# A change to a kernel

A Trainium2 kernel in raw Bass. Each change is traced through the code before it is run; then its result is given, and at the end why.

## The inputs

From the reference program:

~~~python
D_MODEL = 1024
BATCH = 1
SEQ = 512
DEPTH = 1
CTX_LEN = 256
GRID_W = 64
CHUNK = 64
EPS = 1e-6
GLA_HEADS = 4
GLA_DK = 64
GLA_DV = 128
GLA_INNER = GLA_HEADS * GLA_DV
GLA_RANK = 16
GLA_GATE_NORM = 16.0
SSD_HEADS = 8
SSD_P = 64
SSD_N = 64
SSD_GROUPS = 2
SSD_INNER = SSD_HEADS * SSD_P
SSD_CONV_DIM = SSD_INNER + 2 * SSD_GROUPS * SSD_N
CONV_K = 3
D_MIX = GLA_INNER + SSD_INNER
D_FF = -(-8 * D_MODEL // (3 * 256)) * 256
PROJ_SIZES = (GLA_HEADS * GLA_DK, GLA_HEADS * GLA_DK, GLA_INNER, GLA_INNER, 2 * GLA_RANK,
              SSD_INNER, SSD_CONV_DIM, 2 * SSD_HEADS)
D_IN_PROJ = sum(PROJ_SIZES)
PROJ_SPLITS = tuple(int(s) for s in np.cumsum(PROJ_SIZES)[:-1])
DEPTH_2 = 2
N_BRANCH = 4
BRANCH_WIDTH = 256
HEAD_DIM = 64
N_HEADS = BRANCH_WIDTH // HEAD_DIM
MLA_Q_RANK = 256
MLA_KV_RANK = 128
MLA_NOPE_DIM = 64
MLA_ROPE_DIM = 32
MLA_V_DIM = BRANCH_WIDTH // N_HEADS
ROPE_BASE = 10000.0
CONV_CH = BRANCH_WIDTH
CONV_WIDTH = 31
FORGET_BIAS_INIT = 3.0
TOP_K = 2
def setup_inputs(seed=0):
    out = dict(first_inputs(seed))
    for name, value in second_inputs(seed + 1).items():
        if name != "x":
            out[name + "_2"] = value
    return out
def setup_inputs(seed=0):
    import zlib
    import numpy as np
    out = dict(_drawn_inputs(seed))
    spreads = {}
    factors = {'conv_b': 4.02,
     'gla_bg_f': 2.769,
     'gla_bg_b': 2.969,
     'b_gate_2': 8.0,
     'b_forget_2': 56.232,
     'mla_q_norm_2': 8.0,
     'mla_kv_norm_2': 8.0,
     'conv_b_2': 6.546,
     'conv_ln_g_2': 7.291,
     'conv_ln_b_2': 8.0,
     'b_router_group_2': 4.623,
     'b_router_expert_2': 6.121}
    for name, (base, spread) in spreads.items():
        noise = np.random.default_rng([zlib.crc32(name.encode()), seed]).standard_normal(out[name].shape)
        drawn = base * np.exp(spread * noise) if base else spread * noise
        out[name] = jnp.asarray(drawn.astype(out[name].dtype))
    for name, factor in factors.items():
        out[name] = (out[name] * factor).astype(out[name].dtype)
    return out
~~~

## The kernel

This version passes the check below. Parts that the changes do not touch are left out, as marked.

~~~python
from contextlib import ExitStack, contextmanager
import numpy as np
import concourse.bass as bass
from concourse import mybir
F32 = mybir.dt.float32
F32R = mybir.dt.float32r
I32 = mybir.dt.int32
U32 = mybir.dt.uint32
ALU = mybir.AluOpType
ACT = mybir.ActivationFunctionType
AX = mybir.AxisListType
P = 128
D = 1024
KD = D // P
LAT, CTX = 512, 256
LT, CT = LAT // P, CTX // P
NT = LT + CT
# ... lines 18 to 32 left out
H2 = 4
# ... lines 34 to 36 left out
CW = 31
NE, EF = 32, 256
GROUPS, PER_GROUP = 4, 8
CAP = 80
OVER = (2 * LAT - 1) // CAP
# ... lines 42 to 47 stand in the diff
A_CHUNKS = 12 + 6 + 2 + 11 + 11
B_CHUNKS = 5 + 1 + 8 + 2 + 2 * NE
def build(nc, t):
    with ExitStack() as ctx:
# ... lines 52 to 57 left out
        def S(name):
            table = ring_sems if name in RING else layer_sems if inside["now"] else block_sems
            if name not in table:
                spare = [s for n, s in block_sems.items() if n not in taken] if table is layer_sems else []
                if spare:
                    n = next(n for n in block_sems if n not in taken)
                    taken.add(n)
                    table[name] = block_sems[n]
                else:
                    table[name] = ctx.enter_context(nc.semaphore(name if table is not layer_sems else "layer_" + name))
            return table[name]
# ... lines 69 to 75 left out
        ps = ctx.enter_context(nc.psum_tensor("banks", [P, 8, HB], F32))
# ... lines 77 to 85 left out
        ident = sb("ident", [P, P])
        u_le = sb("u_le", [P, P])
        u_ge = sb("u_ge", [P, P])
        u_lt = sb("u_lt", [P, P])
        n_ge = sb("n_ge", [P, P])
        ones = sb("ones", [P, P])
# ... lines 92 to 94 left out
        eps_b = sb("eps_b", [P, 1])
        one_c = sb("one_c", [P, 1])
# ... lines 97 to 115 left out
        def rendezvous(eng, name):
            passed[name] = passed.get(name, 0) + 1
            eng.drain().then_inc(S("stage_done"), 1)
            eng.wait_ge(S("stage_done"), 4 * passed[name])
        def mm(out, pairs):
            pairs = list(pairs)
            for i, (l, r) in enumerate(pairs):
                last = nc.tensor.matmul(out, l, r, start=(i == 0), stop=(i == len(pairs) - 1))
            return last
# ... lines 125 to 151 left out
        def split_hi(act, n, q, it, s):
# ... lines 153 to 155 left out
            nc.scalar.activation(hi_unit(s[1]), unit_of(ring, n, q), ACT.Copy).then_inc(S("unit_hi"), 1)
# ... lines 157 to 159 left out
        def parts_hi(act, name, hi, src):
            for h, x in zip(hi, src):
                nc.scalar.activation(h, x, ACT.Copy).then_inc(S(name + "_hi"), 1)
# ... lines 163 to 177 left out
        def A(at, *shape):
            return cut(at, *shape)[0]
# ... lines 180 to 198 left out
        dt_sp = A(15360, NT, 16)
        dt_a = A(15456, NT, 16)
        a_neg = A(15552, 16)
# ... lines 202 to 207 left out
        sp_t1 = A(23700, 512)
# ... lines 209 to 283 left out
        def mod_act(act):
# ... lines 285 to 293 left out
            nc.scalar.activation(c_silu, ps[:, 5, 0:16].rearrange("p (r k) -> p k r", r=2), ACT.Silu).then_inc(S("cond_silu"), 1)
            act.wait_ge(S("x_in"), 32)
            rms_act(act, "pre", pre_rows, sq_junk)
        def mod_pe(pe):
            pe.sem_inc(S("chunk_free"), SLOTS)
            pe.wait_ge(S("cond_in"), 48)
            nc.tensor.transpose(ps[:, 5, 0:64], mod_tmp[0:64, :], ident[0:64, 0:64]).then_inc(S("cond_acc"), 1)
            pe.wait_ge(S("cond_silu"), 1)
            def rows(n, it):
                landed(pe, N_MOD + n, it)
                mm(ps[0:2, n % 4, :], [(c_silu[:, k, :], slot(N_MOD + n)[:, k, :]) for k in range(KD)]).then_inc(S("mod_acc"), 1)
# ... lines 305 to 314 left out
            nc.tensor.transpose(ps[:, 7, 64:118], convw_tmp[0:54, :], ident[0:54, 0:54]).then_inc(S("cols_acc"), 1)
# ... lines 316 to 325 left out
        def mod_dve(dve):
# ... lines 327 to 331 left out
            dve.sem_inc(S("mod_col"), 2)
# ... lines 333 to 336 left out
            def columns(n, it):
                dve.wait_ge(S("mod_turn"), it * SLOTS + (n + 1))
                at = bass.ds(it * (4 * SLOTS) + 4 * n, 4)
                V.tensor_tensor(by_cond[:, at, :], ps[:, 4 + n % 2, 0:8].rearrange("p (c r) -> p c r", r=2),
                                bias_c[:, at][:, :, None].to_broadcast([P, 4, 2]), ALU.add).then_inc(S("mod_col"), 1)
# ... lines 342 to 365 left out
        def rms_act(act, name, rows, junk):
# ... lines 367 to 370 left out
            nc.scalar.activation(stat[:, 8:8 + n], stat[:, 0:n], ACT.Sqrt, bias=eps_a[:, :], scale=1.0 / D).then_inc(S(name + "_rms"), 1)
# ... lines 372 to 399 left out
        def modulated(chunk):
            def write(k, t0, w, src):
                r = 48 if t0 >= LT else 0
                return nc.scalar.activation(hT[:, k, t0 * P:t0 * P + w], src, ACT.Identity,
                                            scale=cols[:, r + 8 * (chunk + 1) + k:r + 8 * (chunk + 1) + k + 1],
                                            bias=cols[:, r + 8 * chunk + k:r + 8 * chunk + k + 1])
# ... lines 406 to 412 left out
        tok_of = lambda i: slice(i * P, (i + 1) * P)
# ... lines 414 to 425 left out
        def proj_pe(pe):
# ... lines 427 to 438 left out
            for c, k0 in col_jobs:
                next_chunk(c)
                for s0, sw in strips:
                    mm(ps[:, bank(), 0:sw], [(slot(N_IN + c)[:, k, k0 * P:(k0 + 1) * P], hT[:, k, s0:s0 + sw]) for k in range(KD)]).then_inc(S("proj_acc"), 1)
                    g += 1
            w = slot(N_IN + 1)
            for d in range(2):
                for s0, sw in strips:
                    mm(ps[0:GR, bank(), 0:sw], [(w[:, k, 272 + GR * d:272 + GR * (d + 1)], hT[:, k, s0:s0 + sw]) for k in range(KD)]).then_inc(S("proj_acc"), 1)
                    g += 1
            pe.wait_ge(S("gate_in"), 8 * 16)
            for i in range(NT):
                mm(ps[:, bank(), 0:16], [(hT[:, k, tok_of(i)], w[:, k, 256:272]) for k in range(KD)]
                   + [(ones[0:1, :], dt_b[0:1, :])]).then_inc(S("proj_acc"), 1)
                g += 1
            gate_inputs = g
            for r, (c, i, c0, wd) in enumerate(row_jobs):
                next_chunk(c)
                mm(ps[:, bank(), 0:wd], [(hT[:, k, tok_of(i)], slot(N_IN + c)[:, k, c0:c0 + wd]) for k in range(KD)]).then_inc(S("proj_acc"), 1)
# ... lines 458 to 465 left out
                for d in range(2):
                    last = mm(ps[:, 4 + j % 2, 256 * d:256 * (d + 1)],
                              [(lr_t[0:GR + 1, d, tok_of(j)], gate_w[0:GR + 1, d, :])])
                last.then_inc(S("logit_acc"), 1)
        def proj_act(act):
            A_ = nc.scalar.activation
            for d, n in enumerate(("f", "b")):
                act.dma_start(gate_w[0:GR, d, :], t["gla_wg_" + n][0]).then_inc(S("gate_in"), 16)
                act.dma_start(gate_w[GR:GR + 1, d, :], t["gla_bg_" + n]).then_inc(S("gate_in"), 16)
                act.dma_start(dt_b[0:1, SH * d:SH * (d + 1)], t["dt_bias_" + n]).then_inc(S("gate_in"), 16)
# ... lines 476 to 481 stand in the diff
                act.wait_ge(S("proj_acc"), g + 1)
# ... lines 483 to 489 left out
                for s0, sw in strips:
                    copy(lr_t[0:GR, d, s0:s0 + sw], lambda b: b[0:GR, 0:sw])
# ... lines 492 to 498 stand in the diff
                    act.wait_ge(S("logit_acc"), j + 1)
                    if j:
                        act.wait_ge(S("logit_free"), j)
                    A_(sp_t1, ps[:, 4 + j % 2, :], ACT.Abs)
                    act.drain()
# ... lines 504 to 518 stand in the diff
                A_(xbc[:, k, LAT:LAT + CTX], conv_ctx[k], ACT.Silu, bias=gains_c[:, 16 + k:17 + k])
        def proj_pool(pool):
# ... lines 521 to 523 left out
        def proj_dve(dve):
# ... lines 525 to 548 left out
            flat = dt_sp.rearrange("p a b -> p (a b)")
            dve.wait_ge(S("dt_log"), 1)
            V.tensor_scalar(sp_t2[:, 0:96], sp_t1[:, 0:96], 1.0, None, ALU.add)
# ... lines 552 to 554 left out
            V.reciprocal(sp_t2[:, 0:96], sp_t2[:, 0:96])
            dve.drain()
            V.tensor_tensor(sp_t2[:, 0:96], sp_t2[:, 0:96], sp_t1[:, 0:96], ALU.mult)
            V.tensor_tensor(sp_t2[:, 96:192], sp_t1[:, 0:96], sp_t1[:, 0:96], ALU.mult)
            dve.drain()
            V.tensor_tensor(sp_t2[:, 0:96], sp_t2[:, 0:96], sp_t1[:, 96:192], ALU.mult)
            V.tensor_tensor(sp_t2[:, 96:192], sp_t1[:, 0:96], sp_t2[:, 96:192], ALU.subtract)
# ... lines 562 to 569 left out
        def ssd_prep_pe(pe):
            for i in range(NT):
# ... lines 572 to 576 left out
                nc.tensor.transpose(ps[:, b + 1, 0:P], xbc[:, 4, tok_of(i)], ident[:, :]).then_inc(S("xb_acc"), 1)
# ... lines 578 to 584 left out
        def ssd_prep_act(act):
            A_ = nc.scalar.activation
            for i in range(NT):
# ... lines 588 to 590 left out
                A_(xb_tok[:, i, 512:640], ps[:, b + 1, 0:P], ACT.Copy).then_inc(S("xb_free"), 1)
            for i in range(LT):
                act.wait_ge(S("sc_acc"), i + 1)
                A_(s_sc[:, i, :, :], ps[:, 4 + i % 2, 0:256].rearrange("p (a b) -> p a b", a=SG), ACT.Copy).then_inc(S("sc_free"), 1)
# ... lines 595 to 603 left out
        def scan_pe(pe):
            m = 0
            for n, (d, i) in enumerate(SCAN):
# ... lines 607 to 622 left out
                mm(ps[:, 3, 8:16], [(ones[:, :], a)]).then_inc(S("ssd_cum"), 1)
# ... lines 624 to 633 left out
                mm(ps[:, 6, :], [(xb_tok[:, i, 512:640], s_xw)]).then_inc(S("ssd_bx"), 1)
# ... lines 635 to 651 left out
        def scan_act(act):
            A_ = nc.scalar.activation
            m = 0
            for n, (d, i) in enumerate(SCAN):
# ... lines 656 to 662 left out
                A_(g_ecol, ps[:, 7, 0:2], ACT.Exp, scale=0.5 / GATE_NORM).then_inc(S("gla_half"), 1)
# ... lines 664 to 669 left out
                A_(s_sm[:, 32:40], s_sm[:, 8:16], ACT.Exp).then_inc(S("ssd_small"), 1)
                act.wait_ge(S("gla_dist"), n + 1)
                A_(g_eq, g_dist, ACT.Exp, scale=1.0 / GATE_NORM)
                A_(g_ek, g_dist, ACT.Exp, scale=-1.0 / GATE_NORM).then_inc(S("gla_exp"), 1)
                act.wait_ge(S("ssd_wd"), n + 1)
                A_(s_sm[:, 24:32], s_sm[:, 24:32], ACT.Exp).then_inc(S("ssd_wexp"), 1)
# ... lines 676 to 678 left out
                A_(s_l, s_l, ACT.Exp).then_inc(S("ssd_l"), 1)
# ... lines 680 to 685 left out
        def scan_dve(dve):
# ... lines 687 to 694 left out
            for n, (d, i) in enumerate(SCAN):
# ... lines 696 to 722 left out
                V.tensor_tensor(s_xw.rearrange("p (h k) -> p h k", h=SH), xs, heads(s_sm[:, 24:32], SH, 64), ALU.mult).then_inc(S("ssd_xw"), 1)
# ... lines 724 to 728 left out
                if lat:
# ... lines 730 to 735 left out
                    V.tensor_tensor(g_att, ps[:, 0, :].rearrange("p (h k) -> p h k", h=GH),
                                    up_to[d][:, None, :].to_broadcast([P, GH, P]), ALU.mult).then_inc(S("gla_attm"), 1)
# ... lines 738 to 807 left out
        def merge_act(act):
# ... lines 809 to 812 left out
            nc.scalar.activation(stat[:, 40:48], stat[:, 16:24], ACT.Sqrt, bias=eps_a[:, :], scale=1.0 / 256).then_inc(S("merge_rms"), 1)
# ... lines 814 to 835 left out
        def post_root(act, name, i):
            nc.scalar.activation(stat[:, 40 + i:41 + i], stat[:, 36 + i:37 + i], ACT.Identity, bias=eps_a[:, :], scale=1.0 / D)
            act.drain()
            nc.scalar.activation(stat[:, 8 + i:9 + i], stat[:, 32 + i:33 + i], ACT.Sqrt, bias=stat[:, 40 + i:41 + i], scale=1.0 / D).then_inc(S(name + "_rms"), 1)
# ... lines 840 to 848 left out
        def out_act(act):
# ... lines 850 to 855 left out
            for i in range(LT):
# ... lines 857 to 859 left out
                nc.scalar.activation(stat[:, 20 + i:21 + i], stat[:, i:i + 1], ACT.Sqrt, bias=eps_a[:, :], scale=1.0 / D).then_inc(S("ffn_rms"), 1)
# ... lines 861 to 883 left out
        def up_pe(pe):
            pe.wait_ge(S("ffn_turn_free"), KD)
            pe.sem_inc(S("unit_used"), 2)
# ... lines 887 to 907 left out
        def up_act(act):
# ... lines 909 to 911 left out
            for it, u in rounds(act, UP, SLOTS):
# ... lines 913 to 917 left out
                for f in range(2):
# ... lines 919 to 921 left out
                    nc.scalar.activation(ffn_sil[:, f, :], ps[:, 4 * (u % 2) + 2 * f, :], ACT.Silu).then_inc(S("ffn_silu"), 1)
        def up_dve(dve):
            dve.sem_inc(S("ffn_free"), 4)
# ... lines 925 to 947 left out
        def down_pe(pe):
            for k in range(FT):
                n, f = N_DN + k // 2, k % 2
                pe.wait_ge(S("unit_lo"), U_DN + k + 1)
                for i in range(LT):
                    for h in range(2):
                        last = mm3(ps[:, 2 * i + h, :], [(hid_hi[:, k % 2, tok_of(i)], hid_lo[:, k, tok_of(i)],
# ... lines 955 to 968 left out
        def down_act(act):
            for k in range(FT):
# ... lines 971 to 973 left out
                nc.scalar.activation(hid_hi[:, k % 2, :], hid[:, k, :], ACT.Copy)
                nc.scalar.activation(hi_unit(k), down_unit(ring, k), ACT.Copy)
# ... lines 976 to 981 left out
        yT = A(0, 4, 2, LAT)
# ... lines 983 to 986 left out
        q_raw = A(9360, LT, H2, MD)
        k_raw = A(10896, LT, H2, MD)
        v_mla = A(12432, LT, H2, P)
        mq_t = A(14480, H2, LAT)
        mk_t = A(16528, H2, LAT)
# ... lines 992 to 995 left out
        s_q = A(6144, H2, LAT)
        s_k = A(8192, 2, LAT)
        s_v = A(9216, LT, H2, P)
        f_q = A(11264, H2, LAT)
# ... lines 1000 to 1015 stand in the diff
        px_lo = [A_r(20540 + LAT * k, LAT) for k in range(KD)]
# ... lines 1017 to 1086 left out
        f_log = sb("f_log", [P, LT, H2])
# ... lines 1088 to 1090 left out
        c2 = cols[:, 0:103]
# ... lines 1092 to 1115 left out
        def rope_pe(pe):
            pe.wait_ge(S("pos_float"), 1)
            nc.tensor.transpose(ps[:, 6, 0:LT], pos_f[:, :], ident[0:LT, 0:LT]).then_inc(S("pos_acc"), 1)
# ... lines 1119 to 1143 left out
        def layer_consts_act(act, lay):
# ... lines 1145 to 1149 left out
            act.dma_start(f_bias[:, :], at_layer("b_forget_2", lay).broadcast_to([P, H2])).then_inc(S("fbias_in"), 16)
# ... lines 1151 to 1161 left out
        def mla_pe(pe, R):
            pe.sem_inc(S("x_ready"), LT)
            turn_pe(pe, "x_turn", x_res, LT, "x_ready")
            pe.wait_ge(S("rows_in"), 7 * 16)
            nc.tensor.transpose(ps[:, 7, 0:103], rows_tmp[0:103, :], ident[0:103, 0:103]).then_inc(S("c2_acc"), 1)
            pe.wait_ge(S("x_turn_free"), KD)
            landed(pe, N_Z0, R)
            for i in range(LT):
                mm(ps[:, 2 + i, 0:420], [(hT[:, k, tok_of(i)], slot(N_Z0)[:, k, 0:420]) for k in range(KD)]).then_inc(S("z0_acc"), 1)
# ... lines 1171 to 1174 left out
            for i in range(LT):
                mm(ps[:, 2 + i, 0:384], [(cq_t[:, k, tok_of(i)], slot(N_UQ)[:, k, 0:384]) for k in range(2)]).then_inc(S("uq_acc"), 1)
            for i in range(LT):
                pe.wait_ge(S("uq_free"), i + 1)
                mm(ps[:, 2 + i, :], [(ckv_t[:, tok_of(i)], slot(N_UQ)[:, 2, :])]).then_inc(S("uq_acc"), 1)
            pe.drain().then_inc(S("chunk_free"), 1)
            pe.wait_ge(S("roped"), 1)
            for g in range(2 * H2):
# ... lines 1183 to 1185 left out
                for i in range(LT):
                    last = nc.tensor.transpose(ps[0:MD, 6 + g % 2, i * P:(i + 1) * P], src[:, i, g // 2, :], ident[:, :])
                last.then_inc(S("mqk_acc"), 1)
            pe.wait_ge(S("mqk_free"), 2 * H2)
        def mla_act(act):
            A_ = nc.scalar.activation
            turn_act(act, "x_turn", LT, plain)
            for i in range(LT):
                act.wait_ge(S("z0_acc"), i + 1)
                A_(z0[:, i, :], ps[:, 2 + i, 0:420], ACT.Copy)
            act.drain().then_inc(S("z0_full"), 1)
            for i in range(LT):
                A_(mla_p[:, 0, 0:256], z0[:, i, 0:256], ACT.Square, accum_out=stat[:, i:i + 1])
                A_(mla_p[:, 1, 0:128], z0[:, i, 256:384], ACT.Square, accum_out=stat[:, 4 + i:5 + i])
# ... lines 1200 to 1205 stand in the diff
            A_(f_tmp[:, :, :], f_tmp[:, :, :], ACT.Exp, scale=-1.0)
            act.drain()
            A_(stat[:, 32:48], f_tmp[:, :, :].rearrange("p a b -> p (a b)"), ACT.Ln, bias=one_c[:, :]).then_inc(S("f_ln"), 1)
            act.wait_ge(S("c2_full"), 1)
            def scaled(k, t0, w, src):
                dst = cq_t[:, k, :] if k < 2 else ckv_t
                return A_(dst, src, ACT.Identity, scale=c2[:, k:k + 1])
            turn_act(act, "z0_turn", LT, scaled, nk=3)
            act.wait_ge(S("v_zero"), 1)
            for i in range(LT):
                act.wait_ge(S("uq_acc"), i + 1)
                A_(q_raw[:, i, :, :], ps[:, 2 + i, 0:384].rearrange("p (h d) -> p h d", h=H2), ACT.Copy).then_inc(S("uq_free"), 1)
            for i in range(LT):
                act.wait_ge(S("uq_acc"), LT + i + 1)
                kv = ps[:, 2 + i, :].rearrange("p (h d) -> p h d", h=H2)
                A_(k_raw[:, i, :, 0:64], kv[:, :, 0:64], ACT.Copy)
                for e in range(2):
                    A_(v_mla[:, i, e::2, 64 * e:64 * (e + 1)], kv[:, e::2, 64:128], ACT.Copy)
            act.drain().then_inc(S("uq_full"), 1)
            for g in range(2 * H2):
                act.wait_ge(S("mqk_acc"), g + 1)
                A_((mq_t, mk_t)[g % 2][0:MD, g // 2, :], ps[0:MD, 6 + g % 2, :], ACT.Copy).then_inc(S("mqk_free"), 1)
        def mla_dve(dve):
# ... lines 1229 to 1231 left out
            V.tensor_copy(c2, ps[:, 7, 0:103]).then_inc(S("c2_full"), 1)
            dve.wait_ge(S("z0_full"), 1)
            dve.wait_ge(S("fbias_in"), 16)
            V.tensor_tensor(f_log[:, :, :], z0[:, :, 416:420], f_bias[:, None, :].to_broadcast([P, LT, H2]), ALU.add).then_inc(S("f_biased"), 1)
            dve.wait_ge(S("z0_rms"), 1)
            V.reciprocal(stat[:, 16:24], stat[:, 8:16])
# ... lines 1238 to 1243 left out
            fl = f_log[:, :, :].rearrange("p a b -> p (a b)")
# ... lines 1245 to 1282 left out
        def soft_pe(pe, nm, q, k, v, p, pt, row=None):
            def scores(u):
# ... lines 1285 to 1292 left out
                nc.tensor.matmul(ps[:, u % 2, w - P:w], ident[:, :], causal[:, :], start=False, stop=True).then_inc(S(nm + "_acc"), 1)
# ... lines 1294 to 1316 left out
        def soft_act(act, nm, p, pt, scale, branch):
            def turned(u):
# ... lines 1319 to 1322 left out
                nc.scalar.activation(pt[h % 2][:, 0:i + 1, tok_of(i)], ps[:, 2 + u % 2, 0:(i + 1) * P].rearrange("p (a b) -> p a b", b=P),
                                     ACT.Copy).then_inc(S(nm + "_ptc"), 1)
# ... lines 1325 to 1338 left out
        def soft_dve(dve, nm, p, scale):
            V = nc.vector
            for u in range(UNITS + 1):
                c = u % 2
                if u < UNITS:
# ... lines 1344 to 1346 left out
                    V.tensor_scalar(stat[:, c:c + 1], stat[:, 4 + c:5 + c], -scale, None, ALU.mult).then_inc(S(nm + "_max"), 1)
# ... lines 1348 to 1354 left out
        def pj_pe(pe, R):
            pe.sem_inc(S("unit_used"), 2)
# ... lines 1357 to 1385 left out
        def pj_act(act, R):
# ... lines 1387 to 1409 left out
            for j in (2, 3, 0, 1):
# ... lines 1411 to 1413 left out
                else:
                    A_(hp[:, j, CW - 1:], ps[:, g % 8, :], ACT.Copy)
# ... lines 1416 to 1419 left out
            qk_tiles(s_q, s_k)
            unit_run(2, 3, split)
            for i in range(LT):
                act.wait_ge(S("pj_acc"), g + 1)
                vv = ps[:, g % 8, :].rearrange("p (s h d) -> p s h d", s=2, h=H2)
                for s, dst in enumerate((s_v, f_v)):
                    for e in range(2):
                        A_(dst[:, i, e::2, 64 * e:64 * (e + 1)], vv[:, s, e::2, :], ACT.Copy)
# ... lines 1428 to 1431 left out
        def pj_dve(dve):
# ... lines 1433 to 1442 left out
            nc.vector.tensor_tensor(hp[:, :, CW - 1:], hp[:, :, CW - 1:], c_sig, ALU.mult)
# ... lines 1444 to 1448 left out
        TAPS_PJ = 2 * (4 * 4 - 5)
        def conv_taps(dve, a, b):
            V = nc.vector
            for w in range(a, min(b, CW)):
                for k in range(2):
                    col = c2[:, 35 + 2 * w + k:36 + 2 * w + k]
                    if w == 0:
                        V.tensor_scalar(c_acc[:, k, :], hp[:, k, 0:LAT], col, c2[:, 97 + k:98 + k], ALU.mult, ALU.add)
                    else:
                        V.scalar_tensor_tensor(c_acc[:, k, :], hp[:, k, w:w + LAT], col, c_acc[:, k, :], ALU.mult, ALU.add)
                dve.drain()
        def pj_pool(pool):
# ... lines 1461 to 1486 stand in the diff
        def sb_pe(pe):
# ... lines 1488 to 1493 stand in the diff
                h, k, q0 = sb_unit(u)
                pe.wait_ge(S("sb_a"), u + 1)
                cuts = [(q0, q0 + P), (q0 + P, LAT)] if h % 2 == 0 and k < LT - 1 else [(q0, LAT)]
                for n, (a, b) in enumerate(cuts):
                    last = nc.tensor.matmul(ps[:, 4 + h // 2, a:b], s_v[:, k, h, :], sb_a[:, k, a:b],
                                            start=(h % 2 == 0 and k == LT - 1), stop=(h % 2 == 1 and k == 0))
                last.then_inc(S("sb_pv"), 1)
            logits(0)
            for u in range(UNITS):
# ... lines 1503 to 1523 stand in the diff
                    act.wait_ge(S("sb_z"), u + 1)
                    if u >= 2:
                        act.wait_ge(S("sb_sp"), u - 1)
                    tt = sb_t[:, u % 2, q0:LAT]
                    A_(tt, ps[:, u % 2, q0:LAT], ACT.Abs)
                    act.drain()
# ... lines 1530 to 1539 stand in the diff
        def sb_dve(dve):
            V = nc.vector
            for u in range(UNITS + 2):
                if u < UNITS:
                    h, k, q0 = sb_unit(u)
                    dve.wait_ge(S("sb_ln"), u + 1)
                    if h:
                        dve.wait_ge(S("sb_acc"), LT * h)
                    V.scalar_tensor_tensor(sb_sp[:, k, q0:LAT], ps[:, u % 2, q0:LAT], 0.0, sb_t[:, u % 2, q0:LAT], ALU.max, ALU.add)
                    dve.drain()
# ... lines 1550 to 1581 stand in the diff
                n, c0 = N_GT + j, 2468 + j * HB
                load(sp, n, R, [(slot(n)[:, 0:4, :], w[:, 0:4, c0:c0 + HB]), (slot(n)[:, 4:8, :], w[:, 4:8, c0:c0 + HB])])
# ... lines 1584 to 1587 left out
        def gate_pe(pe, R):
            for j in range(8):
                br, half = divmod(j, 2)
                n = N_GT + j
                for q in range(4):
# ... lines 1593 to 1595 left out
                    for d in range(4):
# ... lines 1597 to 1599 left out
                        last = mm3(ps[:, d, :], [(hi_cols(q, e, d * P, P), slot_lo(n)[:, k, d * P:(d + 1) * P], gx_hi[k], hT_lo[k])
                                                 for e, k in enumerate((2 * q, 2 * q + 1))], q == 0, q == 3)
# ... lines 1602 to 1607 stand in the diff
                        last.then_inc(S("unit_used"), 1)
                pe.drain().then_inc(S("unit_used"), 1)
                pe.drain().then_inc(S("chunk_free"), 1)
            pe.wait_ge(S("gt_free"), 32)
            for q in range(4):
                pe.wait_ge(S("mg_lo"), 2 * q + 2)
                pe.wait_ge(S("unit_lo"), U_GT + 32 + q + 1)
                for i in range(LT):
                    last = mm3(ps[:, i, :], [(mg_hi[:, k, tok_of(i)], mg_lo[:, k, tok_of(i)], hi_cols(q, e, 0, HB), slot_lo(N_WO)[:, k, :])
# ... lines 1617 to 1622 left out
        def wo_tile_pe(pe, i):
            if i >= 2:
                pe.wait_ge(S("wo_free"), i - 1)
            for q in range(4):
                if i == 0:
                    pe.wait_ge(S("unit_lo"), U_GT + 36 + q + 1)
                last = mm3(ps[:, 4 + i % 2, :], [(mg_hi[:, k, tok_of(i)], mg_lo[:, k, tok_of(i)], wo_hi[:, q, e, :], slot_lo(N_WO + 1)[:, k, :])
# ... lines 1630 to 1642 left out
        def wo_unit(chunks, q):
            return chunks[(N_WO + 1) % SLOTS][:, 2 * q:2 * q + 2, :]
# ... lines 1645 to 1651 stand in the diff
            split(0, 0)
            parts_hi(act, "gx", gx_hi[2:], hT_lat[2:])
            def merged_part(a, b):
                for k in range(a, b):
                    act.wait_ge(S("gt_free"), 25 + k)
# ... lines 1657 to 1662 stand in the diff
                    if g >= 2:
                        act.wait_ge(S("gt_free"), g - 1)
                    col = 3 + 8 * (j // 2) + 4 * (j % 2) + d
                    nc.scalar.activation(gate_s[:, g % 2, :], ps[:, d, :], ACT.Sigmoid, bias=c2[:, col:col + 1]).then_inc(S("gt_sig"), 1)
# ... lines 1667 to 1671 left out
            for q in range(4):
                nc.scalar.activation(wo_hi[:, q, :, :], wo_unit(ring, q), ACT.Copy).then_inc(S("unit_hi"), 1)
        def gate_dve(dve):
# ... lines 1675 to 1701 left out
            for i in range(LT):
# ... lines 1703 to 1706 left out
                ln_stats(dve, "ln1", i, (0,))
# ... lines 1708 to 1713 left out
        def ln_load(act, lay, which):
            act.dma_start(ln_row[:, 0, :], at_layer(which + "_g_2", lay).broadcast_to([P, D])).then_inc(S(which + "_in"), 16)
            act.dma_start(ln_row[:, 1, :], at_layer(which + "_b_2", lay).broadcast_to([P, D])).then_inc(S(which + "_in"), 16)
        def ln_act(act, which):
            for i in range(LT):
                act.wait_ge(S(which + "_var"), i + 1)
                nc.scalar.activation(stat[:, i:i + 1], mv[:, i, 1:2], ACT.Sqrt, bias=eps_b[:, :]).then_inc(S(which + "_std"), 1)
# ... lines 1721 to 1742 left out
        def route_act(act, lay):
            A_ = nc.scalar.activation
            def shifted(i):
                act.wait_ge(S("lg_tok"), i + 1)
                A_(lgT[0:36, tok_of(i)], ps[0:36, 6 + i % 2, 0:P], ACT.Identity, bias=b_rt[0:36, 0:1]).then_inc(S("lg_bias"), 1)
            act.wait_ge(S("wrt_in"), 4 * 16)
            for i in range(LT):
                act.wait_ge(S("ln1_var"), i + 1)
                A_(stat[:, i:i + 1], mv[:, i, 1:2], ACT.Sqrt, bias=eps_b[:, :]).then_inc(S("ln1_std"), 1)
# ... lines 1752 to 1754 left out
                A_(hT[:, :, tok_of(i)], ps[:, 2 * (i % 2):2 * (i % 2) + 2, :].rearrange("p a (b n) -> p (a b) n", n=P), ACT.Copy).then_inc(S("m_copied"), 1)
# ... lines 1756 to 1760 left out
            A_(gex, gex, ACT.Exp).then_inc(S("lg_exp"), 1)
            act.wait_ge(S("e_diff"), 1)
            A_(e_w[:, 1, :], e_w[:, 1, :], ACT.Exp).then_inc(S("e_exp"), 1)
        def route_pe(pe):
# ... lines 1765 to 1772 left out
            def logits(i):
# ... lines 1774 to 1776 left out
                mm(ps[0:36, 6 + i % 2, 0:P], [(w_rt[:, k, :], hT[:, k, tok_of(i)]) for k in range(KD)]).then_inc(S("lg_tok"), 1)
# ... lines 1778 to 1802 left out
            mm(ps[0:CAP, 6, 0:XBLK], [(pl_oh[:, j, :], bl_oh[:, j, :]) for j in range(2 * LT)]).then_inc(S("tab_acc"), 1)
        def route_dve(dve):
# ... lines 1805 to 1809 left out
                ln_tile(dve, "ln1", i - 1)
                wo_tile_dve(dve, i)
            ln_tile(dve, "ln1", LT - 1)
# ... lines 1813 to 1823 left out
            V.tensor_tensor(gex, lg[:, :, 0:4], gmx[:, :, 0:1].to_broadcast([P, LT, 4]), ALU.subtract).then_inc(S("lg_shift"), 1)
# ... lines 1825 to 1937 left out
        def experts_sp(sp, lay, R):
# ... lines 1939 to 1952 left out
            with sp.If(n_over > 0):
                sp.wait_ge(S("chunk_free"), N_B + B_CHUNKS + SLOTS + SLOTS * R)
                sp.sem_inc(S("ov_dn"), 1)
# ... lines 1956 to 1961 left out
                sp.sem_inc(S("ov_end"), 1)
# ... lines 1963 to 2049 left out
        def experts_act(act, R):
# ... lines 2051 to 2102 left out
            with overflows(act):
                act.sem_inc(S("ov_xt"), 1)
# ... lines 2105 to 2116 left out
        def experts_dve(dve):
# ... lines 2118 to 2141 left out
            def first():
                dve.sem_inc(S("ex_yb"), 1)
                for c in range(2):
                    dve.sem_inc(S(f"yb_out{c}"), 16)
# ... lines 2146 to 2168 left out
            with overflows(dve):
                dve.sem_inc(S("ov_yb"), 1)
                dve.sem_inc(S("ov_out"), 16)
# ... lines 2172 to 2183 left out
        def experts_pool(pool):
# ... lines 2185 to 2199 left out
            with overflows(pool):
                before = pool.value_load(go_i[0:1, 1:2], min_val=0, max_val=LAYERS - 1) * (16 * OVER)
                pool.wait_ge(S("ex_tx"), NE)
                with pool.Fori(0, OVER, 1) as k:
                    pool.wait_ge(S("ov_xt"), k + 1)
                    pool.sem_inc(S("clearing"), 1)
                    rows(k + NE, 0).then_inc(S("ov_in"), 16)
                    pool.wait_ge(S("ov_in"), before + 16 * k + 16)
                    pool.sem_inc(S("ov_x"), 1)
# ... lines 2209 to 2227 left out
        def set_back(eng, name, n, clear=()):
            eng.drain().then_inc(S("all_done"), 1)
            eng.wait_ge(S("all_done"), n * 4 + 4)
            if name == "pool":
                eng.sem_inc(S("clearing"), 1)
# ... lines 2233 to 2249 left out
        def _(pe):
# ... lines 2251 to 2254 left out
            turn_pe(pe, "pre_turn", x_hat, NT, "pre_hat")
# ... lines 2256 to 2271 left out
            with in_layer("pe"), pe.Fori(0, LAYERS, 1) as lay:
# ... lines 2273 to 2275 left out
                soft_pe(pe, "mla", lambda h, i: mq_t[0:MD, h, tok_of(i)], lambda h, w: mk_t[0:MD, h, 0:w], v_mla, mla_p, mla_pt)
                rendezvous(pe, "pe")
                pj_pe(pe, R)
# ... lines 2279 to 2286 stand in the diff
                route_pe(pe)
                rendezvous(pe, "pe")
# ... lines 2289 to 2292 left out
        def _(act):
# ... lines 2294 to 2297 left out
            turn_act(act, "pre_turn", NT, modulated(0))
# ... lines 2299 to 2315 left out
            with in_layer("act"), act.Fori(0, LAYERS, 1) as lay:
# ... lines 2317 to 2321 left out
                rendezvous(act, "act")
                pj_act(act, R)
# ... lines 2324 to 2332 stand in the diff
                route_act(act, lay)
                rendezvous(act, "act")
# ... lines 2335 to 2341 left out
        def _(dve):
# ... lines 2343 to 2362 left out
            with in_layer("dve"), dve.Fori(0, LAYERS, 1) as lay:
# ... lines 2364 to 2366 left out
                rendezvous(dve, "dve")
                pj_dve(dve)
# ... lines 2369 to 2376 stand in the diff
                route_dve(dve)
                rendezvous(dve, "dve")
# ... lines 2379 to 2383 left out
        def _(pool):
# ... lines 2385 to 2393 left out
            with in_layer("pool"), pool.Fori(0, LAYERS, 1) as lay:
                for _ in range(2):
                    rendezvous(pool, "pool")
# ... lines 2397 to 2404 stand in the diff
                for n in early:
                    pool.sem_clear(layer_sems[n])
# ... lines 2407 to 2432 left out
~~~

## The check

Each version is built for the chip and then run in the instruction-level simulator with its race detector on. The run must end, and the outputs must be finite and agree with the reference within bounds. A version can fail by a data race, a semaphore race, a deadlock, NaN or inf, wrong values, a read of memory that it has not written, or a refusal by the build. The simulator fills memory that was never written with NaN and refuses most reads of bytes that still belong to an earlier tile.

## Change 1, to the kernel above

~~~diff
--- before.py
+++ after.py
@@ -42,6 +42,7 @@
 XBLK = NE + OVER
 MORE = (LAT - 1) // CAP
 NEG = -1.0e30
+EXP_LN = "natural_log_exp_and_others"
 EARLY = ("mla_", "z0_", "uq_", "c2_", "rop", "mqk_", "x_turn", "v_zero", "px_", "pj_", "cv_", "sb_")
 SLOTS = 4
 LENT = 17
@@ -476,6 +477,7 @@
                 act.dma_start(a_neg[:, SH * d:SH * (d + 1)], t["a_log_" + n].broadcast_to([P, SH])).then_inc(S("gate_in"), 16)
             act.dma_start(d_skip, t["d_skip"].broadcast_to([P, SH])).then_inc(S("skip_in"), 16)
             g = 0
+            nc.scalar.preload_act_table_set(EXP_LN)
             act.wait_ge(S("img_zero"), 1)
             def copy(dst, src, f=ACT.Copy):
                 nonlocal g
@@ -492,7 +494,18 @@
             for i in range(NT):
                 copy(dt_sp[:, i, :], lambda b: b[:, 0:16])
             dsts = {2: qk, 3: v_gla, 4: r_silu, 5: z_silu}
+            def dt_logs():
+                act.wait_ge(S("gate_in"), 8 * 16)
+                act.drain()
+                A_(sp_t1[:, 0:96], dt_sp.rearrange("p a b -> p (a b)"), ACT.Abs)
+                act.drain()
+                A_(sp_t1[:, 0:96], sp_t1[:, 0:96], ACT.Exp, scale=-1.0)
+                A_(a_neg, a_neg, ACT.Exp)
+                act.drain()
+                A_(sp_t1[:, 96:192], sp_t1[:, 0:96], ACT.Ln, bias=one_c[:, :]).then_inc(S("dt_log"), 1)
             for r, (c, i, c0, w) in enumerate(row_jobs):
+                if r == 2 * NT:
+                    dt_logs()
                 copy(dsts[c][:, i, c0:c0 + w], lambda b: b[:, 0:w], ACT.Silu if c in (4, 5) else ACT.Copy)
                 j = logit_at(r)
                 if j is not None:
@@ -504,15 +517,6 @@
                     A_(sp_t1, sp_t1, ACT.Exp, scale=-1.0)
                     act.drain()
                     A_(sp_t2, sp_t1, ACT.Ln, bias=one_c[:, :]).then_inc(S("logit_log"), 1)
-                if r == 2 * NT:
-                    act.wait_ge(S("gate_in"), 8 * 16)
-                    act.drain()
-                    A_(sp_t1[:, 0:96], dt_sp.rearrange("p a b -> p (a b)"), ACT.Abs)
-                    act.drain()
-                    A_(sp_t1[:, 0:96], sp_t1[:, 0:96], ACT.Exp, scale=-1.0)
-                    A_(a_neg, a_neg, ACT.Exp)
-                    act.drain()
-                    A_(sp_t1[:, 96:192], sp_t1[:, 0:96], ACT.Ln, bias=one_c[:, :]).then_inc(S("dt_log"), 1)
             for k in range(CONV_T):
                 act.wait_ge(S("conv_acc"), k + 1)
                 A_(xbc[:, k, 0:LAT], conv_lat[k], ACT.Silu, bias=gains_c[:, 16 + k:17 + k])
@@ -1000,16 +1004,15 @@
         f_k = A(13312, 2, LAT)
         f_v = A(14336, LT, H2, P)
         hp = A(16384, 2, LAT + CW - 1)
-        c_acc = A(17468, 2, LAT)
+        c_acc = A(5120, 2, LAT)
         c_sig = A(18492, 2, LAT)
         c_sq = c_sig
         c_rs = A(16384, LAT)
         sb_sp = A(19600, LT, LAT)
         sb_t = A(21648, 2, LAT)
         sb_a = A(22672, LT, LAT)
-        f_row = A(19600, LAT)
-        f_pick = A(10240, H2, P)
-        u_cum = A(21648, LT, LAT)
+        f_row = A(4096, LAT)
+        f_pick = A(4608, H2, P)
         fox_p = A(16384, 2, LAT)
         fox_pt = [A(6144, LT, LAT), A(8192, LT, LAT)]
         px_hi = [A_r(1024 + LAT * k, LAT) for k in range(6)] + [A_r(19516 + LAT * k, LAT) for k in range(2)]
@@ -1200,6 +1203,7 @@
                 act.drain()
             A_(stat[:, 8:12], stat[:, 0:4], ACT.Sqrt, bias=eps_b[:, :], scale=1.0 / 256)
             A_(stat[:, 12:16], stat[:, 4:8], ACT.Sqrt, bias=eps_b[:, :], scale=1.0 / 128).then_inc(S("z0_rms"), 1)
+            nc.scalar.preload_act_table_set(EXP_LN)
             act.wait_ge(S("f_biased"), 1)
             A_(f_tmp[:, :, :], f_log[:, :, :], ACT.Abs)
             act.drain()
@@ -1461,26 +1465,44 @@
             for m in (s_q, s_v, f_q, f_v):
                 nc.gpsimd.memset(m, 0.0)
             nc.gpsimd.memset(hp[:, :, 0:CW - 1], 0.0)
+            nc.gpsimd.tensor_copy(f_pick[0:H2, :, :], ident[0:H2, 0:H2, None].to_broadcast([H2, H2, P]))
             pool.drain().then_inc(S("pj_zero"), 1)
-        def conv_dve(dve):
+        SQ_AT, HAT_AT, MEAN_AT, VAR_AT, ROOT_AT = 11, 15, 9, 12, 13
+        def conv_mean_pe(pe):
+            pe.wait_ge(S("f_row_out"), 1)
+            pe.wait_ge(S("cv_full"), 1)
+            mm(ps[:, 7, :], [(ones[:, :], c_acc[:, k, :]) for k in range(2)]).then_inc(S("cv_mean"), 1)
+        def conv_var_pe(pe):
+            pe.wait_ge(S("cv_sq"), 1)
+            mm(ps[:, 7, :], [(ones[:, :], c_sq[:, k, :]) for k in range(2)]).then_inc(S("cv_var"), 1)
+        def conv_centre_dve(dve):
             V = nc.vector
-            dve.drain().then_inc(S("cv_full"), 1)
-            V.tensor_copy(f_pick[0:H2, :, :], ident[0:H2, 0:H2, None].to_broadcast([H2, H2, P]))
             dve.wait_ge(S("cv_mean"), 1)
             for k in range(2):
-                V.scalar_tensor_tensor(c_acc[:, k, :], ps[:, 4, :], -1.0 / 256, c_acc[:, k, :], ALU.mult, ALU.add)
+                V.scalar_tensor_tensor(c_acc[:, k, :], ps[:, 7, :], -1.0 / 256, c_acc[:, k, :], ALU.mult, ALU.add)
             dve.drain()
             V.tensor_tensor(c_sq, c_acc, c_acc, ALU.mult).then_inc(S("cv_sq"), 1)
+        def conv_root_act(act):
+            act.wait_ge(S("cv_var"), 1)
+            nc.scalar.activation(c_rs, ps[:, 7, :], ACT.Ln, bias=eps_b[:, :], scale=1.0 / 256)
+            act.drain()
+            nc.scalar.activation(c_rs, c_rs, ACT.Exp, scale=-0.5).then_inc(S("cv_std"), 1)
+        def conv_hat_dve(dve):
             dve.wait_ge(S("cv_std"), 1)
-            V.reciprocal(c_rs, c_rs)
-            dve.drain()
-            V.tensor_tensor(c_acc, c_acc, c_rs[:, None, :].to_broadcast([P, 2, LAT]), ALU.mult).then_inc(S("cv_hat"), 1)
-        def conv_act(act):
-            act.wait_ge(S("cv_var"), 1)
-            nc.scalar.activation(c_rs, ps[:, 5, :], ACT.Sqrt, bias=eps_b[:, :], scale=1.0 / 256).then_inc(S("cv_std"), 1)
+            nc.vector.tensor_tensor(c_acc, c_acc, c_rs[:, None, :].to_broadcast([P, 2, LAT]), ALU.mult).then_inc(S("cv_hat"), 1)
+        def conv_silu_act(act):
             act.wait_ge(S("cv_hat"), 1)
             for k in range(2):
-                nc.scalar.activation(yT[:, 2, k, :], c_acc[:, k, :], ACT.Silu, scale=c2[:, 99 + k:100 + k], bias=c2[:, 101 + k:102 + k])
+                nc.scalar.activation(yT[:, 2, k, :], c_acc[:, k, :], ACT.Silu, scale=c2[:, 99 + k:100 + k],
+                                     bias=c2[:, 101 + k:102 + k]).then_inc(S("cv_y"), 1)
+            act.wait_ge(S("cv_y"), 2)
+        def fsum_pe(pe):
+            for i in range(LT):
+                last = mm(ps[0:H2, 7, tok_of(i)], [(f_log[:, j, :], (ones if j < i else u_le)[:, :]) for j in range(i + 1)])
+            last.then_inc(S("fsum_acc"), 1)
+        def fsum_act(act):
+            act.wait_ge(S("fsum_acc"), 1)
+            nc.scalar.activation(f_row[0:H2, :], ps[0:H2, 7, :], ACT.Copy, scale=-1.0).then_inc(S("f_row_out"), 1)
         def sb_unit(u):
             h, j = divmod(u, LT)
             return h, LT - 1 - j, (LT - 1 - j) * P
@@ -1488,6 +1510,7 @@
             def logits(u):
                 h, k, q0 = sb_unit(u)
                 if u >= 2:
+                    pe.wait_ge(S("sb_zc"), u - 1)
                     pe.wait_ge(S("sb_sp"), u - 1)
                 nc.tensor.matmul(ps[:, u % 2, q0:LAT], s_k[:, h // 2, tok_of(k)], s_q[:, h, q0:LAT], start=True, stop=True).then_inc(S("sb_z"), 1)
             def values(u):
@@ -1503,21 +1526,27 @@
                 h, k, q0 = sb_unit(u)
                 if u + 1 < UNITS:
                     logits(u + 1)
+                if u == 0:
+                    fsum_pe(pe)
                 pe.wait_ge(S("sb_sp"), u + 1)
                 if u >= 2:
-                    pe.wait_ge(S("sb_min"), u - 1)
+                    pe.wait_ge(S("sb_log"), u - 1)
                 b = 2 + u % 2
-                nc.tensor.matmul(ps[:, b, q0:LAT], s_k[:, h // 2, tok_of(k)], s_q[:, h, q0:LAT], start=True, stop=False)
-                last = nc.tensor.matmul(ps[:, b, q0:LAT], n_ge[:, :], sb_sp[:, k, q0:LAT], start=False, stop=(k == LT - 1))
+                last = nc.tensor.matmul(ps[:, b, q0:LAT], n_ge[:, :], sb_sp[:, k, q0:LAT], start=True, stop=(k == LT - 1))
                 for j in range(k + 1, LT):
                     last = nc.tensor.matmul(ps[:, b, j * P:LAT], nones[:, :], sb_sp[:, j, j * P:LAT], start=False, stop=(j == LT - 1))
                 last.then_inc(S("sb_acc"), 1)
+                if u == MEAN_AT:
+                    conv_mean_pe(pe)
+                if u == VAR_AT:
+                    conv_var_pe(pe)
                 if u >= 2:
                     values(u - 2)
             for u in (UNITS - 2, UNITS - 1):
                 values(u)
         def sb_act(act):
             A_ = nc.scalar.activation
+            nc.scalar.preload_act_table_set(EXP_LN)
             for u in range(UNITS + 2):
                 if u < UNITS:
                     h, k, q0 = sb_unit(u)
@@ -1530,10 +1559,17 @@
                     A_(tt, tt, ACT.Exp, scale=-1.0)
                     act.drain()
                     A_(tt, tt, ACT.Ln, bias=one_c[:, :]).then_inc(S("sb_ln"), 1)
+                    if u >= LT:
+                        act.wait_ge(S("sb_pv"), u - LT + 1)
+                    A_(sb_a[:, k, q0:LAT], ps[:, u % 2, q0:LAT], ACT.Copy).then_inc(S("sb_zc"), 1)
                 if u >= 2:
                     h, k, q0 = sb_unit(u - 2)
-                    act.wait_ge(S("sb_min"), u - 1)
+                    act.wait_ge(S("sb_log"), u - 1)
                     A_(sb_a[:, k, q0:LAT], sb_a[:, k, q0:LAT], ACT.Exp).then_inc(S("sb_exp"), 1)
+                if u == 1:
+                    fsum_act(act)
+                if u == ROOT_AT:
+                    conv_root_act(act)
             for r in range(2):
                 act.wait_ge(S("sb_pv"), (2 * r + 2) * LT)
                 A_(yT[:, 1, r, :], ps[:, 4 + r, :], ACT.Copy)
@@ -1550,32 +1586,21 @@
                     V.tensor_tensor(sb_sp[:, k, q0:q0 + P], sb_sp[:, k, q0:q0 + P], u_lt[:, :], ALU.mult)
                     dve.drain().then_inc(S("sb_sp"), 1)
                 conv_taps(dve, TAPS_PJ + u, TAPS_PJ + u + 1)
+                if u == CW - TAPS_PJ - 1:
+                    dve.sem_inc(S("cv_full"), 1)
+                if u == SQ_AT:
+                    conv_centre_dve(dve)
+                if u == HAT_AT:
+                    conv_hat_dve(dve)
                 if u and u <= UNITS:
                     h, k, q0 = sb_unit(u - 1)
                     dve.wait_ge(S("sb_acc"), u)
-                    if u > LT:
-                        dve.wait_ge(S("sb_pv"), u - LT)
-                    V.tensor_scalar(sb_a[:, k, q0:LAT], ps[:, 2 + (u - 1) % 2, q0:LAT], 0.0, None, ALU.min).then_inc(S("sb_min"), 1)
+                    dve.wait_ge(S("sb_zc"), u)
+                    V.tensor_tensor(sb_a[:, k, q0:LAT], sb_a[:, k, q0:LAT], ps[:, 2 + (u - 1) % 2, q0:LAT], ALU.add).then_inc(S("sb_log"), 1)
                 if u >= 2:
                     h, k, q0 = sb_unit(u - 2)
                     dve.wait_ge(S("sb_exp"), u - 1)
                     V.tensor_tensor(sb_a[:, k, q0:q0 + P], sb_a[:, k, q0:q0 + P], u_lt[:, :], ALU.mult).then_inc(S("sb_a"), 1)
-        def fsum_pool(pool):
-            nc.gpsimd.memset(u_cum, 1.0)
-            pool.drain()
-            nc.gpsimd.affine_select(out=u_cum, in_=u_cum, compare_op=ALU.is_ge, fill=0.0, base=0,
-                                    pattern=[[-P, LT], [1, LAT]], channel_multiplier=-1)
-            pool.drain().then_inc(S("ucum_full"), 1)
-        def fsum_pe(pe):
-            pe.wait_ge(S("ucum_full"), 1)
-            pe.wait_ge(S("cv_full"), 1)
-            mm(ps[:, 4, :], [(ones[:, :], c_acc[:, k, :]) for k in range(2)]).then_inc(S("cv_mean"), 1)
-            mm(ps[0:H2, 0, :], [(f_log[:, j, :], u_cum[:, j, :]) for j in range(LT)]).then_inc(S("fsum_acc"), 1)
-            pe.wait_ge(S("cv_sq"), 1)
-            mm(ps[:, 5, :], [(ones[:, :], c_sq[:, k, :]) for k in range(2)]).then_inc(S("cv_var"), 1)
-        def fsum_act(act):
-            act.wait_ge(S("fsum_acc"), 1)
-            nc.scalar.activation(f_row[0:H2, :], ps[0:H2, 0, :], ACT.Copy, scale=-1.0)
         def gate_sp(sp, lay, R):
             w = at_layer("w_in_2", lay).rearrange("a (k p) n -> p (a k) n", p=P)
             for j in range(8):
@@ -1602,6 +1627,8 @@
                         if q == 3:
                             if j == 0 and d == 0:
                                 pe.wait_ge(S("wbr_in"), 4 * 16)
+                            if j == 4 and d == 0:
+                                pe.wait_ge(S("cv_y"), 2)
                             c0 = half * HB + d * P
                             mm(ps[:, 4 + d, :], [(w_br[:, br, k, c0:c0 + P], yT[:, br, k, :]) for k in range(2)]).then_inc(S("gt_acc"), 1)
                     if q < 3:
@@ -1645,7 +1672,6 @@
         def gate_act(act, lay, R):
             for br in range(4):
                 act.dma_start(w_br[:, br, :, :], at_layer("w_branch_2", lay)[:, br, :, :].rearrange("a (k p) n -> p (a k) n", p=P)).then_inc(S("wbr_in"), 16)
-            ln_load(act, lay, "ln1")
             def split(c, q):
                 split_hi(act, N_GT + c, q, R, (U_GT + 4 * c + q, q))
             parts_hi(act, "gx", gx_hi[0:2], hT_lat[0:2])
@@ -1657,6 +1683,9 @@
                     parts_hi(act, "mg", [mg_hi[:, k, :]], [merged[:, k, :]])
             for j in range(8):
                 gate_run(j, split, merged_part)
+                if j == 2:
+                    conv_silu_act(act)
+                    ln_load(act, lay, "ln1")
                 for d in range(4):
                     g = 4 * j + d
                     act.wait_ge(S("gt_acc"), g + 1)
@@ -2279,8 +2308,6 @@
                 rendezvous(pe, "pe")
                 sb_pe(pe)
                 rendezvous(pe, "pe")
-                fsum_pe(pe)
-                rendezvous(pe, "pe")
                 soft_pe(pe, "fox", lambda h, i: f_q[:, h, tok_of(i)], lambda h, w: f_k[:, h // 2, 0:w], f_v, fox_p, fox_pt, f_row)
                 rendezvous(pe, "pe")
                 gate_pe(pe, R)
@@ -2324,9 +2351,6 @@
                 rendezvous(act, "act")
                 sb_act(act)
                 rendezvous(act, "act")
-                fsum_act(act)
-                conv_act(act)
-                rendezvous(act, "act")
                 soft_act(act, "fox", fox_p, fox_pt, 1.0, 3)
                 rendezvous(act, "act")
                 gate_act(act, lay, R)
@@ -2369,8 +2393,6 @@
                 rendezvous(dve, "dve")
                 sb_dve(dve)
                 rendezvous(dve, "dve")
-                conv_dve(dve)
-                rendezvous(dve, "dve")
                 soft_dve(dve, "fox", fox_p, 1.0)
                 rendezvous(dve, "dve")
                 gate_dve(dve)
@@ -2397,8 +2419,6 @@
                 pj_pool(pool)
                 for _ in range(2):
                     rendezvous(pool, "pool")
-                fsum_pool(pool)
-                rendezvous(pool, "pool")
                 rendezvous(pool, "pool")
                 early = [n for n in layer_sems if n.startswith(EARLY)]
                 pool.sem_inc(S("clearing"), 1)
~~~

### Trace

1. Hunks in order.
 - `EXP_LN` is defined; `EARLY`, on the next line, is unchanged.
 - proj_act gets a table preload, and `dt_logs()` moves ahead of the copy and logit block of r = 2*NT (`sp_t1`, `a_neg`, `dt_log`).
 - `c_acc` moves to 5120, `f_row` to 4096, `f_pick` to 4608; `u_cum` goes.
 - mla_act gets a preload. `f_pick` moves to pj_pool.
 - The conv norm is split into mean/var on PE, centre/hat on DVE, root/silu on ACT, with mean, var, centre and root using bank 7 and all using `cv_*`.
 - fsum moves into sb, bank 7.
 - sb: ACT copies z into `sb_a` (`sb_zc`), DVE adds (`sb_log`), and the min goes.
 - gate: PE waits `cv_y`; ACT runs `conv_silu_act` and `ln_load` at j == 2.
 - One rendezvous is removed on each of the four engines, together with fsum and conv_dve.

2. proj_act. Does `dt_logs` clobber a logit's `sp_t1`? The logit chain waits `act.wait_ge(S("logit_free"), j)`, but `logit_at` and most of proj_dve are left out. At r = 2*NT the two blocks swap; whether a logit falls on that r cannot be read from the printed lines. This stays open and is not counted as a fault. `gate_in` 8*16 is still awaited before `a_neg` is read.

3. Addresses. `yT` is 0..4096 and `px_hi[0:6]` is 1024..4096. `f_row` takes 4096..4608, `f_pick` 4608..5120 (4*128), `c_acc` 5120..6144, and `s_q` begins at 6144. Among printed buffers the new places are disjoint. `c_acc` must now survive fox: `fox_pt` begins at 6144 and `fox_p` at 16384, so it does. The gate buffers' addresses are left out.

4. fsum arithmetic. The old mask kept -128j + t - p >= 0. The new sum for output block i uses `ones` for j < i and `u_le` for j = i, which is the same cumulative sum if u_le means p <= t. `u_lt` is used on the key-by-query block as a strict mask, which fits that reading. Four groups open one after another in bank 7 with start on each; the PSUM page of the Trainium skill says only bits are cleared, not data, so finished columns stay. ACT copies them after `fsum_acc`, and PE's `conv_mean_pe` waits `f_row_out` before reusing bank 7.

5. sb counts, UNITS = 16.
 - PE u = 0: logits(0), logits(1), fsum, then `sb_sp` 1. ACT u = 0: z in bank 0, Ln, Copy, `sb_zc` = 1. logits(2) needs `sb_zc` 1 and `sb_sp` 1: both are met by unit 0.
 - Middle, u = 5: ACT waits `sb_pv` 2 before overwriting unit 1's slot. Unit 1 has k = 2; unit 5 has k = 2. values(1) runs on PE at u = 3 after `sb_a` 2, from DVE u = 3, so this closes.
 - Last: DVE u = 17 makes `sb_a` 16, and values(15) follows. No cycle is present.
 - Bank 2 + u%2: PE waits `sb_log` u-1, so unit u-2 has been read.

6. Removing min. For key >= query in the diagonal block, `sb_sp` is masked to zero and the log is plain z, so exp(z) is no longer capped at 1. It is then multiplied by the zero of `u_lt`. This gives NaN only if exp overflows, that is z above about 88; nothing printed suggests such logits.

7. Bank u%2, two readers. After `sb_ln`, DVE's `scalar_tensor_tensor` reads `ps[:, u % 2, q0:LAT]`, while ACT next issues `A_(sb_a..., ps[:, u % 2, q0:LAT], ACT.Copy)`. For u < 4 nothing orders these reads, and the PSUM page counts read against read in one bank and quadrant as a collision on the chip. Neither writes the bytes, so it is not an ordinary data race; whether the simulator's detector reports two reads is not shown. It is a real hazard and a lesser candidate here.

8. Conv chain. TAPS_PJ = 22, so tap 30 is at u = 8, which equals CW - TAPS_PJ - 1 = 8. `conv_taps` ends that tap with `dve.drain()`, then `dve.sem_inc(S("cv_full"), 1)`. The increment is not on the drain itself, but it sits behind one that waits for the engine to go idle.
 - PE u = 9: mean. DVE u = 11: centre, `cv_sq`. PE u = 12: var, which overwrites bank 7 after DVE's reads, since `cv_sq` follows a drain. ACT u = 13: root. DVE u = 15: hat.
 - `c_rs` overlaps `hp`, whose last tap precedes `cv_full`. Each step waits on a strictly earlier one; there is no cycle.
 - Ln then Exp with -0.5 replaces Sqrt and reciprocal correctly.

9. Who consumes `cv_hat` and `cv_y`, and when are they cleared? `conv_silu_act` begins `act.wait_ge(S("cv_hat"), 1)` and now runs inside gate_act at j == 2. Its activations increment `cv_y`, and PE waits `cv_y` 2 at j = 4.
 - The pool runs `early = [n for n in layer_sems if n.startswith(EARLY)]` and then `pool.sem_clear(layer_sems[n])` for each. `EARLY` still contains `"cv_"`, so both names are in the set. The pool body is printed after PE, ACT and DVE, so their names exist by then.
 - Rendezvous count after pj: PE has after pj, after sb, after fox, then gate_pe. Pool has two in the loop plus one, then the clear. The clear therefore starts just when the gate stage starts. Before the change the last `cv_` wait was in conv_act, ahead of the fox rendezvous, and the same clear was safe.

10. Follow layer 0. DVE raises `cv_hat` to 1 at u = 15 in sb. The rendezvous after sb and after fox pass. Pool then clears `cv_hat` to 0 with a short run of sequencer instructions.
 - ACT meanwhile must pass gate rounds j = 0 and j = 1. Each waits on `gt_acc` for four d, with PE doing four q rounds of split matmuls at 512 columns, far longer than the clears.
 - ACT arrives at j == 2 and waits for `cv_hat` >= 1. DVE has no further `cv_hat` increment in this layer. ACT stops; `gt_sig` and `cv_y` stop; PE stops at `gt_free` or at `cv_y` 2; the end-of-stage rendezvous is never reached.

11. Is any order between clear and wait possible? No printed increment from ACT reaches pool between the fox rendezvous and the clear. The clear is thus also unordered with the `cv_hat` wait and with `cv_y`'s increments and wait, which is a semaphore race in kind. Since the `cv_hat` increment is ordered before the clear through the rendezvous, what the run meets is a cleared count and a wait that nothing fulfils.

12. Remaining: `ln_load` moves into j == 2 behind the same wait, so it never issues. `parts_hi` and `w_br` are unchanged. Preloads bring no new operand.

13. Weighing. The strongest finding is `"cv_"` in `EARLY` against `cv_hat` and `cv_y` now living in the gate stage. The clear comes well before the wait, so the forecast is a hang. A detector report of the unordered clear is the close second, and the shared read of bank u%2 third.

Verdict before the run: it deadlocks (chance of passing: 8 in 100).

### Result

The version failed with a data race.

~~~text
PsumBankConflict: PSUM bank conflict (core 0): DVE READ(banks) and the earlier Activation READ(banks) both use PSUM bank 0, partitions 0-31, and nothing orders them: the earlier instruction is Activation instruction #599 and engine DVE is only synchronized with Activation instructions through #598.
Prior Instruction I-7130 : ACT Activation out=[dt.float32@arena_set+24592:[[25000, 128], [1, 128]]] in=[dt.float32@banks_set+384:[[4096, 128], [1, 128]], 0, 1, 0] func=ActivationFunctionType.Copy  update:S[ssd_xw]++1
Current Instruction I-9449 : DVE TensorScalarPtr wait:S[gla_exp]>=1 out=[dt.float32@arena_set+21520:[[25000, 128], [1, 128]]] in=[dt.float32@banks_set+384:[[4096, 128], [1, 128]], 0, dt.float32@arena_set+22032:[[25000, 128], [1, 128]]] op0=AluOpType.max reverse0=False op1=AluOpType.add reverse1=False apply_transpose=False is_tensor_scalar_addr=False is_scalar_tensor_tensor=True is_tensor_tensor_scan=False negate_second_output=False 
~~~

## Trying a fix

Step 7 holds: at unit 0 DVE, synchronized through Ln #598, reads bank 0 beside Copy #599, which raises `sb_zc` (shown as `ssd_xw`). DVE's read must wait for that count. Steps 9 and 10 also hold: `cv_hat` and `cv_y` need names outside `EARLY`.

~~~diff
--- before.py
+++ after.py
@@ -1490,11 +1490,11 @@
         def conv_hat_dve(dve):
             dve.wait_ge(S("cv_std"), 1)
-            nc.vector.tensor_tensor(c_acc, c_acc, c_rs[:, None, :].to_broadcast([P, 2, LAT]), ALU.mult).then_inc(S("cv_hat"), 1)
+            nc.vector.tensor_tensor(c_acc, c_acc, c_rs[:, None, :].to_broadcast([P, 2, LAT]), ALU.mult).then_inc(S("gconv_hat"), 1)
         def conv_silu_act(act):
-            act.wait_ge(S("cv_hat"), 1)
+            act.wait_ge(S("gconv_hat"), 1)
             for k in range(2):
                 nc.scalar.activation(yT[:, 2, k, :], c_acc[:, k, :], ACT.Silu, scale=c2[:, 99 + k:100 + k],
-                                     bias=c2[:, 101 + k:102 + k]).then_inc(S("cv_y"), 1)
-            act.wait_ge(S("cv_y"), 2)
+                                     bias=c2[:, 101 + k:102 + k]).then_inc(S("gconv_y"), 1)
+            act.wait_ge(S("gconv_y"), 2)
         def fsum_pe(pe):
             for i in range(LT):
@@ -1580,4 +1580,5 @@
                     h, k, q0 = sb_unit(u)
                     dve.wait_ge(S("sb_ln"), u + 1)
+                    dve.wait_ge(S("sb_zc"), u + 1)
                     if h:
                         dve.wait_ge(S("sb_acc"), LT * h)
@@ -1629,5 +1630,5 @@
                                 pe.wait_ge(S("wbr_in"), 4 * 16)
                             if j == 4 and d == 0:
-                                pe.wait_ge(S("cv_y"), 2)
+                                pe.wait_ge(S("gconv_y"), 2)
                             c0 = half * HB + d * P
                             mm(ps[:, 4 + d, :], [(w_br[:, br, k, c0:c0 + P], yT[:, br, k, :]) for k in range(2)]).then_inc(S("gt_acc"), 1)
~~~

The added wait puts each DVE read of bank `u % 2` after the ACT copy. It closes no cycle: the copy of unit u needs `values(u - 4)`, which PE issues before `logits(u)`. The two renamed counts escape the early clear and likely fall to the clear at the end of the layer, whose lines are left out; their number is unchanged. The main risks are that clear and left-out gate buffers near `c_acc`. A pass is likelier than not. Chance of passing: 77 in 100.

The patched version passed the check.

The pass confirms the patch as a whole; neither the added wait nor the renaming was run alone, so the hang at `cv_hat` stays unshown, and the patched version was not run on a chip. The wait cures the read conflict. "DVE's read must wait for that count" is too strong: moving the Copy and its `sb_pv` wait ahead of the Ln would let `sb_ln` cover it.

## Why change 1 failed

By the PSUM page of the Trainium skill, two engines' accesses to one bank and quadrant must be ordered, reads included. Before the change ACT's only read of that bank in each unit of `sb_act` was the Abs, drained before the Ln that raises `sb_ln`, so DVE's wait covered it. On a chip, overlapping ScalarE and VectorE reads were measured to raise `PSUM_COLLISION`, mostly with wrong data; whether these two would overlap was not run.

The trace in hindsight. Step 7 found the exact pair and quoted both lines, then set it aside: "Neither writes the bytes, so it is not an ordinary data race; whether the simulator's detector reports two reads is not shown." The same step had already established the hazard on the chip, so the pair should not have been set aside.

"For u < 4 nothing orders these reads" is also too narrow. From u = 4 the `sb_pv` wait looks back to unit u - 4 and orders nothing against DVE's read of unit u.

Step 13 then ranked the pair third, although sb runs before the gate stage, so the conflict is met first. The `EARLY` clear of `cv_hat` and `cv_y` in steps 9 to 11 follows from the printed lines, but its hang was not run. The patched version avoids that clear, having renamed them `gconv_hat` and `gconv_y`.

To carry over. When a change adds a PSUM read after the instruction that raises a semaphore, check whether another engine waiting on that semaphore touches the same bank and quadrant, and count two reads as a conflict unless something else orders them.
